# A change to a kernel

A Trainium2 kernel in raw Bass. Each change is traced through the code before it is run; then its result is given, and at the end why.

## The inputs

From the reference program:

~~~python
D_MODEL = 1024
BATCH = 1
SEQ = 512
DEPTH = 1
DEC_BATCH = 8
DEC_SEQ = 4
PAST_LEN = 4096
PAGE_SIZE = 128
N_BRANCH = 4
BRANCH_W = D_MODEL // N_BRANCH
GDN_H = 4
GDN_DK = 64
GDN_DV = BRANCH_W // GDN_H
HG_H = 4
HG_DK = 64
HG_DV = BRANCH_W // HG_H
SSD_H = 8
SSD_P = BRANCH_W // SSD_H
SSD_N = 64
SSD_G = 2
ML_H = 4
ML_DK = 64
ML_DV = BRANCH_W // ML_H
CONV_K = 4
CHUNK = 64
D_FF = -(-8 * D_MODEL // (3 * 256)) * 256
EPS = 1e-6
NEG = -1e30
GDN_CONV_W = 2 * GDN_H * GDN_DK + GDN_H * GDN_DV
SSD_CONV_W = SSD_H * SSD_P + 2 * SSD_G * SSD_N
IN_SPLITS = (GDN_CONV_W, GDN_H * GDN_DV, GDN_H, GDN_H,
             HG_H * HG_DK, HG_H * HG_DK, HG_H * HG_DV, HG_H * HG_DV,
             SSD_H * SSD_P, SSD_CONV_W, SSD_H,
             ML_H * ML_DK, ML_H * ML_DK, ML_H * ML_DV, ML_H * ML_DV, ML_H, ML_H,
             N_BRANCH * D_MODEL)
kernel_name = 'hybrid_gdn_hgrn2_ssd_mlstm_step'
~~~

The reference program's inputs, by name, type and shape:

~~~text
x_prompt: float32 [1, 512, 1024]
x_sample: float32 [8, 4, 1024]
c_prompt: float32 [1, 1024]
c_sample: float32 [8, 1024]
state_gdn: float32 [1, 8, 4, 64, 64]
state_gdn_conv: float32 [1, 8, 3, 768]
state_hgrn: float32 [1, 8, 4, 64, 64]
state_ssd: float32 [1, 8, 8, 64, 32]
state_ssd_conv: float32 [1, 8, 3, 512]
state_mlstm_c: float32 [1, 8, 4, 64, 64]
state_mlstm_n: float32 [1, 8, 4, 64]
state_mlstm_m: float32 [1, 8, 4]
ada_w: float32 [1, 1024, 6144]
ada_b: float32 [1, 6144]
norm1_w: float32 [1, 1024]
norm2_w: float32 [1, 1024]
w_in: float32 [1, 1024, 7960]
gdn_conv_w: float32 [1, 4, 768]
gdn_conv_b: float32 [1, 768]
gdn_a_log: float32 [1, 4]
gdn_dt_bias: float32 [1, 4]
gdn_norm_w: float32 [1, 64]
hg_lb_logits: float32 [1, 256]
hg_norm_w: float32 [1, 64]
ssd_conv_w: float32 [1, 4, 512]
ssd_conv_b: float32 [1, 512]
ssd_a_log: float32 [1, 8]
ssd_dt_bias: float32 [1, 8]
ssd_d: float32 [1, 8]
ssd_norm_w: float32 [1, 256]
ml_b_i: float32 [1, 4]
ml_b_f: float32 [1, 4]
ml_norm_w: float32 [1, 64]
w_branch: float32 [1, 4, 256, 1024]
w_out: float32 [1, 1024, 1024]
ffn_w_in: float32 [1, 1024, 5632]
ffn_w_out: float32 [1, 2816, 1024]
final_norm_w: float32 [1024]
~~~

## The kernel

This version passes the check below. Parts that the changes do not touch are left out, as marked.

~~~python
from contextlib import ExitStack
import numpy as np
import concourse.bass as bass
from concourse import mybir
F32 = mybir.dt.float32
F32R = mybir.dt.float32r
U32 = mybir.dt.uint32
ALU = mybir.AluOpType
ACT = mybir.ActivationFunctionType
AX = mybir.AxisListType
P = 128
# ... lines 12 to 18 stand in the diff
HN = TA // 2
NT = T // P
FF = 2816
KF = FF // P
DK = 64
EPS = 1e-6
BIG = 1e30
# ... lines 26 to 32 stand in the diff
BR = [GV, GV + 1, HI, HI + 1, SX, SX + 1, MV, MV + 1]
CONV_G, CONV_S = [0, 1, 2, 3, 4, 5], [18, 19, 20, 21]
R_G, R_S, R_M, NR, R_I, R_B = 4, 32, 64, 96, 96, 100
T_G, T_S, T_M, NCOL = 0, 4, 12, 16
LEVELS = [1, 2, 4, 8, 16, 32]
Y_BANK = [6, 0, 2, 6, 0]
# ... lines 39 to 45 stand in the diff
M_FFA = M_WOUT + KD
M_FFB = M_FFA + 2 * KF
# ... lines 48 to 72 left out
class Chain:
    def __init__(self, sem, stages):
        self.sem, self.stages = sem, stages
        self.at = {(t, name): n for n, (t, name, _) in enumerate(stages)}
    def begin(self, eng, t, name):
        n = self.at[(t, name)]
        if n:
            eng.wait_ge(self.sem, n)
    def after(self, eng, t, name):
        eng.wait_ge(self.sem, self.at[(t, name)] + 1)
# ... lines 83 to 145 left out
def levels_of(t):
    return range(len(LEVELS)) if t < NT else range(2)
# ... lines 148 to 160 stand in the diff
for _u, (_kind, _v) in enumerate(SEQUENCE):
    for _part in {"mix": (2, 3), "ada": (1,), "turn": (0,)}[_kind]:
        _bank = _part % 2 if _kind == "mix" else 0 if _kind == "ada" else 1
        BANK_FREE[(_u, _bank)] = _used.get(_bank, 0)
# ... lines 165 to 167 left out
ADA_READ = {v: RESULT[(u, 1)] + 1 for u, (kind, v) in enumerate(SEQUENCE) if kind == "ada"}
TILE_DONE = [RESULT[(u, 3)] + 1 for u, (kind, v) in enumerate(SEQUENCE) if kind == "mix"]
READ_OF = {g: (u, part) for (u, part), g in RESULT.items()}
def units_through(f):
    return TILE_DONE[2 * MIX_ORDER.index(f // 2) + f % 2]
NEEDS = {
# ... lines 174 to 176 left out
    ("h", PRE, "h_lb2"): [("s", PRE, "s_w")],
    ("s", PRE, "s_tail"): [("x", units_through(21))],
# ... lines 179 to 184 stand in the diff
         "h_b": 2.2, "h_g": 3.0, "h_ls": 2.6, "h_ln": 2.6, "h_silu": 3.0, "s_rb": 3.0, "g_y": 1.7, "s_w": 6.1, "s_whi": 1.1, "s_wlo": 1.3,
         "g_tail": 1.8, "g_silu": 0.8, "s_silu": 0.8,
         "g_tokens": 1.2, "g_rows": 1.6, "g_rowsc": 1.7, "g_bcast": 1.0, "g_decay": 0.66, "g_kk": 0.9, "g_first": 0.8, "g_t1": 0.65, "g_x": 1.0, "g_xc": 0.65,
         "g_sk": 1.2, "g_skc": 1.2, "g_u": 0.45, "g_out": 0.8, "g_outc00": 0.8, "g_outc10": 0.5, "g_outc01": 1.3, "g_outc11": 1.3,
# ... lines 189 to 192 left out
SAMPLE_COSTS = {"g_tokens": 0.9, "g_scale": 1.3, "g_bcast": 0.4, "g_diff": 0.7, "g_decay": 0.34, "g_kk": 0.5, "g_lower": 1.0,
                "g_first": 0.4, "g_t1": 0.3, "g_x": 0.5, "g_xc": 0.3, "g_y": 0.5, "g_upd": 0.8, "g_qk": 0.5, "g_aq": 0.3,
                "g_sk": 0.5, "g_skc": 0.25, "g_u": 2.2, "g_uc": 0.5, "g_ut": 0.4, "g_utc": 3.3, "g_out": 2.2, "g_outc": 0.6,
# ... lines 196 to 198 left out
                "s_outc": 3.0, "s_state": 2.0, "s_statec": 3.5, "m_tok": 0.9, "m_scale": 2.6, "m_bcast": 0.5, "m_diff": 0.7,
                "m_decay": 0.34, "m_qk": 0.5, "m_att": 0.6, "m_out": 4.2, "m_outc": 0.8, "m_den": 0.5, "m_denc": 4.5,
                "m_state": 2.0, "m_statec": 2.7, "m_norm": 0.4, "m_normc": 0.5}
def cost(name, engine, t=0):
    tables = (SAMPLE_COSTS, COSTS) if t == NT else (COSTS,)
    for table in tables:
        for k in range(len(name), 2, -1):
            if name[:k] in table:
                return table[name[:k]]
    return COST[engine]
def shared_order(chains):
    free = {"pe": 0.0, "dve": 0.0, "act": 0.0}
    at = {c: 0 for c in chains}
    when = {}
    ready = {c: 0.0 for c in chains}
    out, unit, part_, evac = [], 0, 0, []
    mix_tiles = [u for u, (kind, _) in enumerate(SEQUENCE) if kind == "mix"]
    split, stage_ = 1, 0
    for e in range(2):
        when[("lo", 0, e)] = 0.0
    left = {c: sum(cost(name, eng, t) + 0.1 for t, name, eng in stages) for c, stages in chains.items()}
    while unit < UNITS or any(at[c] < len(chains[c]) for c in chains):
        best = None
        for c in chains:
            if at[c] >= len(chains[c]):
                continue
            t, name, eng = chains[c][at[c]]
            needs = [when.get(("x", n[1]) if n[0] == "x" else n) for n in NEEDS.get((c, t, name), [])]
            if None in needs:
                continue
            start = max([free[eng], ready[c]] + needs)
            rank = start - WEIGHT * left[c]
            if best is None or rank < best_rank - 1e-9:
                best, best_rank = (start, c, t, name, eng), rank
        if evac:
# ... lines 234 to 245 stand in the diff
            kind, v = SEQUENCE[unit]
            bank = part_ % 2 if kind == "mix" else 0 if kind == "ada" else 1
            needs = [("x", BANK_FREE[(unit, bank)])] if BANK_FREE[(unit, bank)] else []
            if kind == "turn":
# ... lines 250 to 257 stand in the diff
        if c == "x" and name == "read":
            free[eng] = start + 0.5
            when[("x", t + 1)] = free[eng]
            evac.pop(0)
        elif c == "x" and eng != "pe":
            free[eng] = start + 0.7
            when[(name[:2], split, stage_ // 2)] = free[eng] + 0.1
            stage_ += 1
            if stage_ == 4:
                split, stage_ = split + 1, 0
        elif c == "x":
            kind, v = SEQUENCE[t]
            free[eng] = start + {"mix": 1.55, "ada": 0.9, "turn": 0.9}[kind]
            if kind == "mix" and part_ % 2:
                when[("half", v, part_ // 2)] = free[eng] + 0.1
            if (unit, part_) in RESULT:
                evac.append((free[eng] + 0.1, RESULT[(unit, part_)]))
# ... lines 275 to 277 left out
        else:
            free[eng] = start + cost(name, eng, t)
            ready[c] = free[eng] + 0.1
            when[(c, t, name)] = ready[c]
            at[c] += 1
            left[c] -= cost(name, eng, t) + 0.1
        out.append((c, t, name, eng))
# ... lines 285 to 287 left out
def trunk(nc, A, O):
    ctx = ExitStack()
    with ctx:
        ctx.enter_context(nc.allow_non_contiguous_dma(reason="state vectors, a few KB"))
        def sb(name, shape):
            return ctx.enter_context(nc.sbuf_tensor(name, shape, F32))
        def sem(name):
            return ctx.enter_context(nc.semaphore(name))
        ps = ctx.enter_context(nc.psum_tensor("ps", [P, 8, 512], F32))
# ... lines 297 to 321 left out
        twice = [("ring", [P, R, SLOT]),
                 ("hT", [P, KD, TA]),
                 ("pj", [P, 30, TA]),
                 ("scr", [P, SCR]),
                 ("high", [P, KD, TA])]
        guards = [nc.sbuf_tensor(name, shape, F32) for name, shape in twice]
        ring, hT, pj, scr, _ = (g.__enter__() for g in guards)
        for g in reversed(guards):
            g.__exit__(None, None, None)
        ring_parts, hT_parts, pj_parts, scr_parts, h_hi = (ctx.enter_context(nc.sbuf_tensor(name + "_parts", shape, F32R)) for name, shape in twice)
        x_out = nc.dram_tensor("x_scratch", [P, KD * TA], F32, kind="Internal").ap()
        def part(at, n):
            return scr[:, at:at + n]
        ada_rows = part(4744, 2048)
        cT = part(C0 - 256, KD * 32).rearrange("p (k b) -> p k b", b=32)
# ... lines 337 to 349 stand in the diff
        g_acc, g_hist, g_spad, g_tail = part(0, 1088), part(1088, 768), part(1856, 336), part(2192, 768)
        bD, bKd, bV, bQ, bDen = part(B0, 512), part(B0 + 2048, 512), part(B0 + 2560, 256), part(B0 + 2816, 512), part(B0 + 1536, 256)
        S_s1 = part(B0 + 512, P).rearrange("k (j v) -> k j v", j=4)
# ... lines 353 to 362 stand in the diff
        w_hi, w_lo = ([scr_parts[:, B0 + (2 * e + q) * PIECE:B0 + (2 * e + q + 1) * PIECE] for e in range(2)] for q in range(2))
        def mix_weights(i, e):
            n, c = load_of[("mixer", i // 2)], i % 2
            return (b[:, n % R, :].rearrange("p (k c) -> p k c", k=KD)[:, 4 * e:4 * e + 4, c * P:(c + 1) * P] for b in (ring, ring_parts))
        def mix_hi(e):
            return wx_hi[:, e, :].rearrange("p (k c) -> p k c", c=P)
        m_hi = [pj_parts[:, f, :] for f in MERGED_HI]
        m_lo = [pj_parts[:, f, :] for f in MERGED]
        f_hi = [pj_parts[:, i, :] for i in range(8)] + [h_hi[:, i, :] for i in range(8)] + [h_lo[:, i, :] for i in range(KF - 16)]
        f_lo = [pj_parts[:, 8 + i, :] for i in range(KF)]
# ... lines 373 to 375 left out
        gates = [pj[:, f, :] for f in GBUF] + [Er[:, :], Vr[:, :]]
        def piece(m):
            if m < M_GATE:
                n, e = first["z"] + m // 2, m % 2
                return n, ring[:, n % R, :].rearrange("p (k c) -> p k c", k=KD)[:, :, e * P:(e + 1) * P]
            if m < M_WOUT:
                n, e = first["gate"] + (m - M_GATE) // 2, m % 2
# ... lines 383 to 404 left out
        d_q = {n: sem(f"d_q_{n}") for n in ("gdn", "hgrn", "ssd", "mlstm")}
# ... lines 406 to 408 left out
        w_split_hi, w_split = sem("w_split_hi"), sem("w_split")
        w_done = sem("w_done")
        gate_read = sem("gate_read")
# ... lines 412 to 414 left out
        z_ready = sem("z_ready")
        q_out = {n: sem(f"q_out_{n}") for n in ("ssd", "gdn", "hgrn", "mlstm")}
# ... lines 417 to 425 left out
        x_done, x_read = sem("x_done"), sem("x_read")
# ... lines 427 to 436 left out
        gdn = Chain(gdn_s, [s for t in (PRE, *PAIRS) for s in gdn_stages(t)])
        hgrn = Chain(hgrn_s, [s for t in (PRE, *PAIRS) for s in hgrn_stages(t)])
        rest = Chain(rest_s, [s for t in (PRE, *tiles) for s in ssd_stages(t)] + [s for t in tiles for s in mlstm_stages(t)])
# ... lines 440 to 448 left out
        for kind, count in phases:
            first[kind] = n
            n += count
        counts = dict(phases)
        window, last_unit, load_of = [("ada1", n) for n in range(8)], {}, {}
        for u, (kind, v) in enumerate(SEQUENCE):
            if kind == "mix" and v % 2 == 0:
                load_of[("mixer", v // 2)] = len(window)
                window.append(("mixer", v // 2))
            if kind == "mix":
                last_unit[("mixer", v // 2)] = RESULT[(u, 3)]
            if kind == "ada":
                for e in range(2):
                    load_of[("ada2", 2 * v + e)] = len(window)
                    window.append(("ada2", 2 * v + e))
                    last_unit[("ada2", 2 * v + e)] = RESULT[(u, 1)]
        tiles_before = {"wout": 0, "ffa": 8, "ffb": 30}
        def landed(eng, slot, n):
            if isinstance(n, int):
                eng.wait_ge(w_in_slot[slot], 32 * (n // R + 1))
            else:
                eng.wait_ge(w_in_slot[slot], n * (32 // R) + (32 - slot * (32 // R)))
        block = ctx.enter_context(nc.Block())
        @block.sync
        def _(sp):
# ... lines 474 to 480 left out
            def load(kind, slot, idx):
                full = ring[:, slot, :]
                if kind in ("ada1", "ada2", "mixer", "z", "wout"):
                    src = kp({"ada1": "ada_w", "ada2": "ada_w", "mixer": "w_in", "z": "w_in", "wout": "w_out"}[kind])
                    if kind in ("mixer", "z"):
                        c0 = GROUP_COLS[(MIX_ORDER if kind == "mixer" else Z_ORDER)[idx]]
# ... lines 487 to 521 left out
            for idx in range(counts["ada1"]):
# ... lines 523 to 530 left out
            for at, name, c in ((R_G, "gdn_dt_bias", 0), (R_S, "ssd_dt_bias", 0), (R_M, "ml_b_f", 0),
                                (R_G, "gdn_a_log", 1), (R_S, "ssd_a_log", 1), (R_M, "ml_b_i", 2)):
# ... lines 533 to 539 stand in the diff
                if held == "ada1":
                    sp.wait_ge(w_used, hidx + 1)
                else:
                    sp.wait_ge(x_done, last_unit[(held, hidx)] + 1)
                load(kind, n % R, idx)
                if n == 11:
                    pre.after(sp, 0, "xc7")
                    sp.dma_start(x_out, part(0, KD * TA)).then_inc(d_xout, 16)
                    sp.dma_start(s_hist[0:3 * NB, :], A["state_ssd_conv"][0].rearrange("b k c -> (b k) c")).then_inc(d_hist, 16)
                    pre.after(sp, 0, "norm1")
                    sp.wait_ge(d_xout, 16)
                    sp.dma_start(g_hist[0:3 * NB, :], A["state_gdn_conv"][0].rearrange("b k c -> (b k) c")).then_inc(d_hist, 16)
                if n == 14:
                    for p in range(2):
                        for q in range(2):
                            at, h = slice(q * DK, (q + 1) * DK), 2 * p + q
                            for Qx, name, d in ((Q_g, "state_gdn", "gdn"), (Q_h, "state_hgrn", "hgrn")):
                                sp.dma_start(Qx[at, p], A[name][0, :, h].rearrange("b k v -> k b v")).then_inc(d_q[d], 16)
                            sp.dma_start(Q_n[at, p, :], A["state_mlstm_n"][0, :, h].rearrange("b k -> k b")).then_inc(d_q["mlstm"], 16)
# ... lines 559 to 565 stand in the diff
            stored_at = [0]
            def store(dst, src):
# ... lines 568 to 573 left out
            def qheads(dst, S, name):
                for p in range(2):
                    for q in range(2):
                        sp.dma_start(dst[:, 2 * p + q].rearrange("b k v -> k b v"), S[q * DK:(q + 1) * DK, p]).then_inc(q_out[name], 16)
            def lift_weights(d):
# ... lines 579 to 585 stand in the diff
                    store(O[5][0, 0, 4 * g + j], S_s[g * DK:(g + 1) * DK, j])
            hgrn.after(sp, NT, "h_statec")
# ... lines 588 to 590 left out
            gdn.after(sp, NT, "g_statec")
            qheads(O[10][0], Q_g, "gdn")
            heads(O[2][0, 0], S_g)
            rest.after(sp, NT, "m_normc")
            lift_weights(1)
            qheads(O[15][0], Q_c, "mlstm")
# ... lines 597 to 599 left out
                    store(O[16][0, :, 2 * p + q].rearrange("b k -> k b"), Q_n[q * DK:(q + 1) * DK, p, :])
                    store(O[8][0, 0, 2 * p + q].unsqueeze(1), S_n[q * DK:(q + 1) * DK, p, 0:1])
# ... lines 602 to 608 stand in the diff
                if idx >= 8 and idx % 2 == 0:
                    lift_weights(idx // 2 - 2)
            for idx in range(R):
                sp.wait_ge(w_split, M_GATE + 2 * (counts["gate"] - R + idx) + 2)
# ... lines 613 to 615 left out
            for idx in range(R):
                sp.wait_ge(w_split, M_WOUT + 2 * idx + 2)
                load("ffa", slot_of("ffa", idx), idx)
            with sp.Fori(0, 4) as i:
                for r in range(R):
                    sp.wait_ge(w_split, i * (2 * R) + (M_FFA + 2 * r + 2))
                    load("ffa", slot_of("ffa", r), i * R + (R + r))
            for idx in range(5 * R, counts["ffa"]):
                sp.wait_ge(w_split, M_FFA + 2 * (idx - R) + 2)
                load("ffa", slot_of("ffa", idx), idx)
            for idx in range(R):
                sp.wait_ge(w_split, M_FFB - 2 * (R - idx) + 2)
                load("ffb", slot_of("ffb", idx), (idx % 2, idx // 2))
            with sp.Fori(0, 3) as i:
                for r in range(R):
                    sp.wait_ge(w_split, i * R + (M_FFB + r + 1))
# ... lines 632 to 638 left out
            for name, n in (("ssd", 8), ("gdn", 4), ("hgrn", 4), ("mlstm", 4)):
                sp.wait_ge(q_out[name], 16 * n)
# ... lines 641 to 643 left out
        def _(pool):
# ... lines 645 to 653 left out
            for chain, name, tl, po, so, d in ((gdn, "g_tailc", g_tail, O[3], O[11], d_tail_g), (rest, "s_tailc", s_tail, O[6], O[14], d_tail_s)):
                chain.after(pool, PRE, name)
# ... lines 656 to 660 left out
        def _(pe):
# ... lines 662 to 677 left out
            pre.after(pe, 0, "ctc")
# ... lines 679 to 705 left out
            def unit_part(u, part_):
# ... lines 707 to 726 left out
                else:
                    pe.wait_ge(x_read, ADA_READ[v])
                    for c in range(4):
                        last = mm(ps[:, bank, c * 9:(c + 1) * 9], rstd[:, c * P:(c + 1) * P], sum_groups)
                if (u, part_) in RESULT:
                    last.then_inc(x_done, 1)
# ... lines 733 to 756 left out
            def gdn_pe():
# ... lines 758 to 908 left out
                outputs(t, 4, lambda h: g_u[0:w, h * DK:(h + 1) * DK], D_, S_g, Q_g, qs, 0).then_inc(gdn_s, 1)
# ... lines 910 to 1024 left out
            def hgrn_pe():
# ... lines 1026 to 1031 left out
                for t in PAIRS[:-1]:
# ... lines 1033 to 1037 left out
                    for n in levels_of(t):
                        hgrn.begin(pe, t, f"h_qk{n}")
                        pair_scores(f(hQK), f(hQK)).then_inc(hgrn_s, 1)
# ... lines 1041 to 1080 left out
                for n in levels_of(t):
                    hgrn.begin(pe, t, f"h_qk{n}")
                    block_scores(t, 6, f(hQK), f(hQK)).then_inc(hgrn_s, 1)
# ... lines 1084 to 1092 left out
                outputs(t, 6, lambda h: hV[0:w, h * DK:(h + 1) * DK], hD[0:w, 0:4 * w].rearrange("m (h l) -> m h l", h=4),
                        S_h, Q_h, f(hQ), 0).then_inc(hgrn_s, 1)
                yield
                hgrn.begin(pe, t, "h_state")
                q_increments(hKd, h_Ue, 6).then_inc(hgrn_s, 1)
                yield
            def rest_pe():
# ... lines 1100 to 1120 left out
                for t in range(NT + 1):
# ... lines 1122 to 1174 left out
                    pe.wait_ge(d_q["ssd"], 128)
# ... lines 1176 to 1194 left out
                for t in range(NT + 1):
# ... lines 1196 to 1229 left out
                    else:
                        rest.begin(pe, t, "m_out")
                        pe.wait_ge(d_q["mlstm"], 128)
# ... lines 1233 to 1258 left out
            def product(m, bank, hi, lo, start=True, stop=True, at=None, tiles_split=None, tiles=act_split):
                pe.wait_ge(w_split, (m if at is None else at) + 1)
# ... lines 1261 to 1273 left out
            for k in range(M_WOUT + LAG):
                if k < M_WOUT:
                    if k >= 2:
                        pe.wait_ge(gate_read, k - 1)
# ... lines 1278 to 1364 left out
        def _(act):
            pre.begin(act, 0, "silc")
            act.wait_ge(d_c, 32)
            act.activation(ctok(pj)[0:NB + 1, :], ctok(pj)[0:NB + 1, :], ACT.Silu).then_inc(pre_s, 1)
            def ada_out(b):
                act.activation(ada_rows[:, b * 512:(b + 1) * 512], ps[:, (2, 3, 6, 7)[b], :], ACT.Copy)
            for d in range(KD):
# ... lines 1372 to 1375 left out
                act.activation(xT0[:, d, 0:T], ps[:, 0, :], ACT.Copy)
                act.activation(xT0[:, d, T:TA], ps[:, 1, 0:NS], ACT.Copy)
# ... lines 1378 to 1387 left out
            two = lambda b: b.rearrange("p (h n) -> p h n", h=2)
            rsqrt(pre, "rs1", two(rstd[:, :]), ps[:, 4:6, 0:HN], 1.0 / D)
            def weights_high(i, e):
# ... lines 1391 to 1395 left out
                elif i:
                    act.wait_ge(x_done, TILE_DONE[i - 1])
                act.activation(mix_hi(e), raw, ACT.Copy).then_inc(x_split_hi, 1)
# ... lines 1399 to 1402 left out
            act.activation(h_hi[:, :, T:TA], hT[:, :, T:TA], ACT.Copy).then_inc(h_split_hi, 1)
# ... lines 1404 to 1407 left out
            def read_group(g):
                act.wait_ge(x_done, g + 1)
                u, part_ = READ_OF[g]
# ... lines 1411 to 1416 stand in the diff
                else:
                    c0 = 16 + 4 * v
                    act.activation(mod[:, c0:c0 + 4, :].rearrange("p c b -> p (c b)"), ps[:, 1, 0:36], ACT.Copy).then_inc(x_read, 1)
            def gdn_act():
                for n, f in enumerate(CONV_G):
                    gdn.begin(act, PRE, f"g_silu{n}")
                    act.activation(pj[:, f, :], g_acc[:, 544 * (n % 2):544 * (n % 2 + 1)], ACT.Silu).then_inc(gdn_s, 1)
                    yield
                for n in range(4):
                    gdn.begin(act, PRE, f"g_l2r{n}")
                    x = part(2176 + 544 * n, TA)
                    act.activation(two(x), ps[:, 4:6, 0:HN], ACT.Ln, bias=colp[:, 3:4])
# ... lines 1429 to 1431 left out
                for t in PAIRS:
# ... lines 1433 to 1437 left out
                    act.activation(gT[0:w, 0:n4], ps[0:w, 4, 0:n4], ACT.Copy).then_inc(gdn_s, 1)
                    yield
                    for n in levels_of(t)[1:]:
                        gdn.begin(act, t, f"g_xc{n}")
                        act.activation(gX[0:w, 0:n4], ps[0:w, 4, 0:n4], ACT.Copy).then_inc(gdn_s, 1)
                        yield
                    gdn.begin(act, t, "g_skc")
                    if t < NT:
                        act.activation(g_w[:, 0:256], ps[:, 4, P:P + 256], ACT.Copy)
                        act.activation(g_sk.rearrange("k (j b x) -> k b j x", j=2, b=2),
                                       ps[:, 4:6, :].rearrange("k b (a x) -> k b a x", x=P)[:, :, 0:4:3, :], ACT.Copy)
                        act.drain().then_inc(gdn_s, 1)
                    else:
                        act.activation(g_sk[:, 0:2 * w], ps[:, 4, 0:2 * w], ACT.Copy).then_inc(gdn_s, 1)
                    yield
            def hgrn_act():
# ... lines 1454 to 1461 left out
                rest.after(act, PRE, "s_w")
                for m in range(2):
                    act.activation(kg[:, m, :], pj[:, HF + m, :], ACT.Sigmoid, scale=-1.0)
                for m in range(2):
                    act.activation(pj[:, HQ + m, :], pj[:, HQ + m, :], ACT.Silu)
                act.drain().then_inc(hgrn_s, 1)
                yield
                a_, b_ = part(C0, TA), part(C0 + 544, TA)
# ... lines 1470 to 1478 left out
                for t in PAIRS:
                    w = 2 * P if t < NT else NS
                    for n in levels_of(t):
                        hgrn.begin(act, t, f"h_dec{n}")
                        act.activation(hEf[:, 0:2 * w], hEf[:, 0:2 * w], ACT.Exp).then_inc(hgrn_s, 1)
                        yield
                    hgrn.begin(act, t, "h_dec")
                    act.activation(hQ[:, 0:2 * w].rearrange("k (p l) -> k p l", p=2), pj[:, HF:HF + 2, t * P:t * P + w], ACT.Exp)
                    act.activation(hEf[:, 0:2 * w], hEf[:, 0:2 * w], ACT.Exp)
                    act.drain().then_inc(hgrn_s, 1)
                    yield
            def rest_act():
                rest.begin(act, PRE, "s_whi")
                act.wait_ge(d_wsm, 80)
                act.activation(wsm_hi, wsm, ACT.Copy).then_inc(rest_s, 1)
# ... lines 1494 to 1497 left out
                act.activation(two(Vr[0:32, :]), ps[R_I:P, 2:4, 0:HN], ACT.Sigmoid)
# ... lines 1499 to 1512 left out
                for n, f in enumerate(CONV_S):
                    rest.begin(act, PRE, f"s_silu{n}")
                    act.activation(pj[:, f, :], s_acc[:, 544 * (n % 2):544 * (n % 2 + 1)], ACT.Silu).then_inc(rest_s, 1)
# ... lines 1516 to 1530 left out
            def high(m, at=None, n_at=None):
                n, src = piece(m)
                landed(act, n % R, n if n_at is None else n_at)
                if m >= 2:
                    act.wait_ge(w_done, (m if at is None else at) + (-1))
                hi, _ = parts(m)
                act.activation(hi, src, ACT.Copy).then_inc(w_split_hi, 1)
            rest.after(act, NT, "m_normc")
# ... lines 1539 to 1548 stand in the diff
                    act.wait_ge(lin_read, k - len(gates) + 1)
                act.activation(two(gates[k % len(gates)]), ps[:, 2 * (k % 2):2 * (k % 2) + 2, 0:HN], ACT.Sigmoid).then_inc(gate_read, 1)
# ... lines 1551 to 1564 stand in the diff
                                       scale=1.0 / (P if n == 2 else DK), bias=colp[:, 3:4])
                    act.drain().then_inc(mid_s, 1)
# ... lines 1567 to 1569 left out
            act.drain()
            for z in (GZ, GZ + 1, HG, HG + 1):
# ... lines 1572 to 1584 stand in the diff
            for j in range(KD):
                high(M_WOUT + j + 2)
            rsqrt(mid, "rs2", two(rstd[:, :]), ps[:, 4:6, 0:HN], 1.0 / D)
            act.wait_ge(normed, KD + 2)
            act.activation(h_hi[:, :, T:TA], hT[:, :, T:TA], ACT.Copy).then_inc(high_done, 1)
# ... lines 1590 to 1592 left out
            def ff_act(i, r, last=False):
                e = r % 2
                m = M_FFA + 2 * ((r + 1) % R) if not last else M_FFB
                for q in range(2):
                    at = i * 2 + (M_FFA + 2 + q)
                    high(m + q, at=at, n_at=i + (first["ffa"] + 1) if not last else None)
                    if q == 0:
                        act.wait_ge(w_done, i * 2 + (M_FFA + 1))
                        act.wait_ge(lin_read, i + (4 * KD - 1))
                        act.activation(two(pair_buf[e][:, :]), ps[:, 2 * e:2 * e + 2, 0:HN], ACT.Silu).then_inc(tile_read, 1)
# ... lines 1603 to 1606 left out
            for k in range(8):
                act.activation(f_hi[k], pj[:, 8 + k, :], ACT.Copy).then_inc(act_hi, 1)
            ff_act(KF - 1, 1, last=True)
            mid.after(act, 0, "ffac")
            for k in range(8, KF):
                act.activation(f_hi[k], pj[:, 8 + k, :], ACT.Copy).then_inc(act_hi, 1)
            with act.Fori(0, 3) as i:
                for r in range(R):
                    high(M_FFB + (2 + r) % R, at=i * R + (M_FFB + 2 + r), n_at=i * R + (first["ffb"] + 2 + r))
            for q in range(2):
                high(M_FFB + 14 + q)
            rsqrt(mid, "rs3", two(rstd[:, :]), ps[:, 4:6, 0:HN], 1.0 / D)
            mid.after(act, 0, "colc3")
# ... lines 1620 to 1624 left out
        def _(dve):
# ... lines 1626 to 1630 left out
            def ts(out, a, s1, s2, op0, op1=None):
                r = dve.tensor_scalar(out, a, s1, s2, op0, *([op1] if op1 is not None else []))
# ... lines 1633 to 1717 left out
            two = lambda b: b.rearrange("p (h n) -> p h n", h=2)
# ... lines 1719 to 1823 left out
            def hgrn_pre():
# ... lines 1825 to 1855 left out
                a_, b_ = part(C0, TA), part(C0 + 544, TA)
# ... lines 1857 to 1900 left out
            def gdn_dve():
                yield from gdn_pre()
                for t in PAIRS[:-1]:
                    c = slice(t * P, (t + 2) * P)
                    v = lambda x: x.rearrange("m (h l) -> m h l", h=8)
                    U_, L_, D_, A_ = v(gU), v(gL), v(gD), v(gAt)
                    f = lambda x: x.rearrange("k (p l) -> k p l", p=2)
                    tok = lambda x: x.rearrange("m (j h v) -> m j h v", j=2, h=4)
                    by_head = lambda kind: cols[:, t:t + 2, kind, T_G:T_G + 4].unsqueeze(3).to_broadcast([P, 2, 4, DK])
# ... lines 1910 to 1918 stand in the diff
                    done(gdn)
                    yield
# ... lines 1921 to 1935 left out
                    tt(by_q(gAt), ps[:, 4:6, 0:256], by_q(gD), MUL)
# ... lines 1937 to 1941 left out
                    yield
                    lv = levels_of(t)
# ... lines 1944 to 1950 stand in the diff
                        yield
                    yield from gdn_prompt_dve(t)
# ... lines 1953 to 1955 left out
                U_, L_, D_, A_ = v(gU), v(gL), v(gD), v(gAt)
# ... lines 1957 to 1974 left out
                tt(gAt[0:w, 0:4 * l].rearrange("m (q x) -> m q x", q=2), ps[0:w, 4:6, 0:2 * l],
# ... lines 1976 to 1981 left out
                lv = levels_of(t)
                for n in lv[1:]:
                    gdn.begin(dve, t, f"g_upd{n}")
                    dve.tensor_tensor(gU[0:w, 0:4 * l], gU[0:w, 0:4 * l], ps[0:w, 5, 0:4 * l], SUB)
                    if n != lv[-1]:
# ... lines 1987 to 2000 left out
                cp(g_u[0:w, 0:256], ps[0:w, 4, 0:256])
                spread(g_Ue, lambda h: g_u[0:w, h * DK:(h + 1) * DK], 4, DK)
# ... lines 2003 to 2014 left out
            def gdn_prompt_dve(t):
                heads = lambda x: x.rearrange("m (p q v) -> m q p v", p=2, q=2)
                for j in range(2):
                    c = slice((t + j) * P, (t + j + 1) * P)
                    for b in range(2):
                        r = half(b)
                        gdn.begin(dve, t, f"g_uc{j}{b}")
                        dve.tensor_tensor(heads(g_ub[b][r, :]), ps[r, 4:6, 0:P].rearrange("m q (p v) -> m q p v", p=2),
# ... lines 2023 to 2038 left out
            def hgrn_dve():
                yield from hgrn_pre()
                for t in PAIRS:
# ... lines 2042 to 2048 left out
                    E_ = f(hEf)
# ... lines 2050 to 2056 left out
                    dve.tensor_tensor(heads(hD), score, every(in_block(K_ID64, t)), MUL)
# ... lines 2058 to 2060 left out
                    for n in levels_of(t):
# ... lines 2062 to 2064 left out
                        out, e = pairs(f(hQK)), pairs(E_)
# ... lines 2066 to 2070 left out
                        dve.copy_predicated(heads(hD), every(in_block(K_M64 + n * DK, t).bitcast(U32)), score)
# ... lines 2072 to 2081 left out
                    if t < NT:
                        dve.tensor_copy(eH[:, :, 0:4], f(hQ)[:, :, DK - 1:2 * P:DK])
                    else:
                        keep_last(eH, f(hQ), t, w, 2)
                    dve.drain()
                    dve.tensor_tensor(f(hQ), f(hQ), pj[:, HQ:HQ + 2, c], MUL)
                    done(hgrn)
                    yield
                    hgrn.begin(dve, t, "h_tokc")
# ... lines 2091 to 2097 stand in the diff
                        states = (S_h, S_h1, S_h2, S_h3, S_h)
                        hgrn.begin(dve, t, "h_outc0")
# ... lines 2100 to 2105 left out
                        carry(S_h, S_h3, eH, 3)
# ... lines 2107 to 2115 left out
                    spread(h_Ue, lambda h: hV[0:w, h * DK:(h + 1) * DK], 4, DK)
# ... lines 2117 to 2265 left out
            gdn.after(dve, NT, "g_statec")
            hgrn.after(dve, NT, "h_statec")
            rest.after(dve, NT, "m_normc")
# ... lines 2269 to 2271 left out
            def low(m, at=None):
                _, src = piece(m)
                hi, lo = parts(m)
                dve.wait_ge(w_split_hi, (m if at is None else at) + 1)
                dve.tensor_tensor(lo, src, hi.bitcast(F32), SUB).then_inc(w_split, 1)
            for m in range(3):
                low(m)
            for n in range(4):
# ... lines 2280 to 2286 stand in the diff
                        tt(o, o, pj[:, gate_t + f, :], MUL)
                    dve.tensor_tensor(rms[n][f], o, o, MUL)
                done(mid)
                low(n + 3)
            for n in range(4):
                gate_t = (GZ, HG, SZ, MO)[n]
# ... lines 2293 to 2296 left out
                    stt(o, o, vt[:, wn:wn + 1], rms[n][f], MUL, MUL)
                low(n + 7)
# ... lines 2299 to 2305 stand in the diff
                dve.drain().then_inc(branch_ready, 1)
            low(11)
# ... lines 2308 to 2311 left out
            for k in range(4 * KD):
                if M_GATE + k + LAG + 1 < M_WOUT + 2:
                    low(M_GATE + k + LAG + 1)
                dve.wait_ge(lin_done, k + 1)
                dve.wait_ge(gate_read, M_GATE + k + 1)
                lift = ps[:, 4 + 2 * (k % 2):6 + 2 * (k % 2), 0:HN]
                gate_t = two(gates[k % len(gates)])
                out = merged_t(pj, k // 4)
                if k % 4 == 0:
                    dve.tensor_tensor(two(out), gate_t, lift, MUL).then_inc(lin_read, 1)
                    dve.drain()
                else:
                    dve.tensor_tensor(two(Rr[:, :]), gate_t, lift, MUL).then_inc(lin_read, 1)
# ... lines 2325 to 2336 left out
            def residual(pieces, d, c0):
# ... lines 2338 to 2340 left out
                n1 = T - HN
                dve.scalar_tensor_tensor(out=xT[:, d, 0:HN], in0=ps[:, 2 * par, 0:HN], scalar=gt[:, 0:1], in1=xT[:, d, 0:HN], op0=MUL, op1=ADD)
                dve.scalar_tensor_tensor(out=xT[:, d, HN:T], in0=ps[:, 2 * par + 1, 0:n1], scalar=gt[:, 0:1], in1=xT[:, d, HN:T], op0=MUL, op1=ADD)
                m = Rr[:, 0:NS].rearrange("p (b t) -> p b t", t=ND)
                tt(m, ps[:, 2 * par + 1, n1:HN].rearrange("p (b t) -> p b t", t=ND), gt[:, 1:9].unsqueeze(2).to_broadcast([P, NB, ND]), MUL)
# ... lines 2346 to 2356 left out
            mid.after(dve, 0, "rs2")
# ... lines 2358 to 2368 left out
            def ff_dve(i, r, last=False):
# ... lines 2370 to 2376 left out
                dve.tensor_tensor(two(out), two(pair_buf[e][:, :]), ps[:, 4 + 2 * e:6 + 2 * e, 0:HN], MUL).then_inc(lin_read, 1)
# ... lines 2378 to 2450 left out
~~~

## The check

Each version is built for the chip and then run in the instruction-level simulator with its race detector on. The run must end, and the outputs must be finite and agree with the reference within bounds. A version can fail by a data race, a semaphore race, a deadlock, NaN or inf, wrong values, a read of memory that it has not written, or a refusal by the build. The simulator fills memory that was never written with NaN and refuses most reads of bytes that still belong to an earlier tile.

## Change 1, to the kernel above

~~~diff
--- before.py
+++ after.py
@@ -12,7 +12,7 @@
 D = 1024
 KD = D // P
 T = 512
-B0, C0, SCR = 5632, 9216, 12672
+B0, C0, SCR = 5120, 8704, 11264
 NB, ND = 8, 4
 NS = NB * ND
 TA = T + NS
@@ -26,7 +26,9 @@
 R = 4
 SLOT = 2048
 MIX_ORDER = [0, 1, 2, 9, 10, 4, 5, 6, 11, 12, 13]
-Z_ORDER = [8, 3, 7, 14]
+EARLY = 2 * len(MIX_ORDER)
+MIX_ORDER += [8, 14]
+Z_ORDER = [3, 7]
 GROUP_COLS = [0, 256, 512, 768, 1032, 1288, 1544, 1800, 2056, 2312, 2568, 2832, 3088, 3344, 3600]
 C_GB, C_GA, C_DT, C_MI, C_MF, C_GATE = 1024, 1028, 2824, 3856, 3860, 3864
 GQ, GK, GV, GZ, HQ, HF, HI, HG, SZ, SX, SB, SC, MQ, MK, MV, MO = 0, 2, 4, 6, 8, 10, 12, 14, 16, 18, 20, 21, 22, 24, 26, 28
@@ -39,7 +41,7 @@
 MERGED, MERGED_HI = [0, 1, 2, 3, 6, 7, 8, 9], [14, 15, 16, 17, 28, 29, 4, 5]
 GBUF = [10, 11, 24, 25, 20, 21]
 Z_TILES = [2 * g + c for g in Z_ORDER for c in range(2)]
-LAG = 4
+LAG = 8
 PIECE = KF // 2 * P
 M_GATE = len(Z_TILES)
 M_WOUT = M_GATE + 4 * KD
@@ -148,13 +150,14 @@
 def blocks_of(t):
     return [slice(0, DK), slice(DK, P)] if t < NT else [slice(0, NS)]
 SEQUENCE = []
-for _n in range(2 * len(MIX_ORDER)):
+for _n in range(EARLY):
     SEQUENCE.append(("mix", _n))
     if _n >= 8 and _n % 2 == 1:
         SEQUENCE.append(("ada", _n // 2 - 4))
     if _n >= 10 and _n % 2 == 0:
         SEQUENCE.append(("turn", _n // 2 - 5))
 SEQUENCE += [("turn", 6), ("ada", 7), ("turn", 7)]
+SEQUENCE += [("mix", _n) for _n in range(EARLY, 2 * len(MIX_ORDER))]
 UNITS = len(SEQUENCE)
 PARTS = {"mix": 4, "ada": 2, "turn": 1}
 RESULT, GROUPS, BANK_FREE, _used = {}, 0, {}, {}
@@ -179,6 +182,7 @@
     ("s", 0, "m_tok"): [("x", units_through(27))],
 }
 WEIGHT = 0.003
+FILL, LOADED = 0.7, 9.0
 COST = {"pe": 1.2, "dve": 1.2, "act": 0.9}
 COSTS = {"g_scale": 2.3, "g_diff": 1.5, "g_lower": 3.0, "g_upd": 1.9, "g_uc": 0.5, "h_diag": 1.8, "h_sc": 1.1,
          "h_add": 1.8, "s_diff": 1.4, "s_att": 1.8, "s_conv": 3.6, "g_conv": 3.6, "s_ri": 4.0, "g_l2sq": 2.4, "g_l2m": 2.4,
@@ -234,12 +238,14 @@
             start = max(free["act"], evac[0][0])
             if best is None or start <= best[0]:
                 best = (start, "x", evac[0][1], "read", "act")
-        if split < len(mix_tiles):
+        late, freed = when.get(("s", NT, "s_statec")), when.get(("x", ADA_READ[6]))
+        late = max(late, freed + LOADED) if late is not None and freed is not None else None
+        if split < (EARLY if late is None else len(mix_tiles)):
             e, side = stage_ // 2, stage_ % 2
             need = ("hi", split, e) if side else ("half", split - 1, e)
             if need in when:
                 eng = "dve" if side else "act"
-                start = max(free[eng], when[need])
+                start = max(free[eng], when[need], late if split >= EARLY else 0.0)
                 if best is None or start <= best[0]:
                     best = (start, "x", split, ("lo" if side else "hi") + str(e), eng)
         if unit < UNITS:
@@ -250,8 +256,16 @@
                 needs.append(("x", ADA_READ[v]))
             if kind == "mix":
                 needs.append(("lo", v, part_ // 2))
-            known = all(n in when for n in needs)
-            start = max([free["pe"]] + [when.get(n, 0.0) for n in needs])
+            filler = kind == "mix" and v >= EARLY
+            known = all(n in when for n in needs) and not (filler and late is None)
+            start = max([free["pe"]] + [when.get(n, 0.0) for n in needs] + ([late + 4.0] if filler and late else []))
+            if filler and known:
+                for c in chains:
+                    if at[c] < len(chains[c]):
+                        t, name, eng = chains[c][at[c]]
+                        begin = max(free[eng], ready[c]) + (0.0 if eng == "pe" else cost(name, eng, t) + 0.1)
+                        if begin < start + FILL:
+                            known = False
             if known and (best is None or start < best[0]):
                 best = (start, "x", unit, f"part{part_}", "pe")
         start, c, t, name, eng = best
@@ -337,13 +351,13 @@
         xT0 = part(0, KD * TA).rearrange("p (k n) -> p k n", n=TA)
         xT = xT0
         Q_s, Q_g, Q_h, Q_c = (pj[:, f:f + 2, :].rearrange("k a n -> k (a n)")[:, 0:1024].rearrange("k (p b v) -> k p b v", p=2, b=NB)
-                              for f in Z_TILES[::2])
-        wx_hi = pj_parts[:, Z_TILES[-2]:Z_TILES[-1] + 1, :].rearrange("p a n -> p (a n)")[:, 0:1024].rearrange("p (e c) -> p e c", e=2)
+                              for f in (SZ, GZ, HG, SB))
+        wx_hi = ctx.enter_context(nc.sbuf_tensor("wx_hi", [P, 2, 512], F32R))
         vrow = part(4488, 2 * P).rearrange("p (a c) -> p a c", a=2)
         wsm = part(C0, KD * P).rearrange("p (k r) -> p k r", k=KD)
         wsm_lo, wsm_hi = (scr_parts[:, at:at + KD * P].rearrange("p (k r) -> p k r", k=KD) for at in (C0, C0 + KD * P))
         gT, gU, gX, gL, gD, gAt, g_vb, g_kn, g_kd, g_qs = (part(512 * n, 512) for n in range(10))
-        g_u, g_u1 = part(5120, 256), part(5376, 256)
+        g_u, g_u1 = gAt[:, 0:256], gAt[:, 256:512]
         g_kb, g_w, g_sk = gX, gX, gT
         g_ub = (g_u, g_u1)
         g_Ue = part(0, 2048)
@@ -353,10 +367,11 @@
         S_cn1 = part(B0 + 640, 256).rearrange("k (s p v) -> k s p v", s=2, p=2)
         b_Ue = part(B0, 2048)
         s_acc, s_spad, s_tail, s_hist = part(B0, 1088), part(B0 + 1088, 224), part(B0 + 1312, 512), part(B0 + 2720, 512)
-        hD, hQK, hEf, hQ = (part(C0 + 512 * n, 512) for n in range(4))
-        hKdV = part(C0 + 2048, 1024)
-        S_h1, S_h2, S_h3 = (part(C0 + 3072 + P * n, P).rearrange("k (p v) -> k p v", p=2) for n in range(3))
-        hKd, hV = hKdV[:, 0:256], hKdV[:, 256:512]
+        hD, hQ, hQK, hEf = (part(C0 + 512 * n, 512) for n in range(4))
+        hKdV = part(C0 + 1024, 1024)
+        S_h1, S_h2, S_h3 = (part(C0 + 2048 + P * n, P).rearrange("k (p v) -> k p v", p=2) for n in range(3))
+        hKdV_s = part(C0 + 2048, 512)
+        hKd, hV = hKdV_s[:, 0:256], hKdV_s[:, 256:512]
         h_Ue = part(C0, 2048)
         hrow2 = part(C0 + 1600, 512)
         h_lo = hT_parts[:, :, :]
@@ -533,7 +548,7 @@
                 w = A[name].shape[1]
                 sp.dma_start(colp[at:at + w, c:c + 1], A[name].rearrange("o h -> h o")).then_inc(d_row, 16)
             sp.dma_start(hrow[64:68, 0:NB * 5:5], A["state_mlstm_m"][0].rearrange("b h -> h b")).then_inc(d_st, 16)
-            loads = window + [("z", n) for n in range(R)]
+            loads = window + [("z", n) for n in range(counts["z"])]
             for n in range(8, len(loads)):
                 kind, idx = loads[n]
                 held, hidx = loads[n - R]
@@ -559,7 +574,7 @@
                     for g in range(2):
                         for j in range(4):
                             sp.dma_start(Qs(Q_s)[g * DK:(g + 1) * DK, j], A["state_ssd"][0, :, 4 * g + j].rearrange("b n v -> n b v")).then_inc(d_q["ssd"], 16)
-            sp.wait_ge(x_done, TILE_DONE[-1])
+            rest.after(sp, NT, "s_statec")
             for p in range(2):
                 for q in range(2):
                     sp.dma_start(Q_c[q * DK:(q + 1) * DK, p], A["state_mlstm_c"][0, :, 2 * p + q].rearrange("b k v -> k b v")).then_inc(d_q["mlstm"], 16)
@@ -579,7 +594,6 @@
                 if d >= 2:
                     sp.wait_ge(lin_done, 4 * (d - 1))
                 sp.dma_start(wb_slot[d % 2], A["w_branch"][0].rearrange("n (k p) c -> p (n k) c", p=P)[:, :, d * P:(d + 1) * P]).then_inc(d_wb[d % 2], 16)
-            rest.after(sp, NT, "s_statec")
             for g in range(2):
                 for j in range(4):
                     sp.dma_start(O[13][0, :, 4 * g + j].rearrange("b n v -> n b v"), Qs(Q_s)[g * DK:(g + 1) * DK, j]).then_inc(q_out["ssd"], 16)
@@ -602,7 +616,10 @@
             store(O[9][0].rearrange("o h -> h o"), MTr[R_M:R_M + 4, T - 1:T])
             store(O[17][0].rearrange("b h -> h b"), MTr[R_M:R_M + 4, T + ND - 1:TA:ND])
             for idx in range(counts["gate"]):
-                sp.wait_ge(w_split, 2 * idx + 2)
+                if idx < 2:
+                    sp.wait_ge(x_done, TILE_DONE[EARLY + 2 * idx + 1])
+                else:
+                    sp.wait_ge(w_split, 2 * idx - 2)
                 load("gate", slot_of("gate", idx), idx)
                 if idx == 7:
                     sp.dma_start(part(0, KD * TA), x_out).then_inc(d_xin, 16)
@@ -1411,6 +1428,8 @@
                 kind, v = SEQUENCE[u]
                 if kind == "mix":
                     f, h = 2 * MIX_ORDER[v // 2] + v % 2, part_ % 2
+                    if f == SZ:
+                        act.wait_ge(q_out["ssd"], 128)
                     act.activation(pj[:, f, h * HN:(h + 1) * HN], ps[:, h, 0:HN], ACT.Copy).then_inc(x_read, 1)
                 elif kind == "ada":
                     act.activation(rstd[:, 0:512], ps[:, 0, :], ACT.Copy).then_inc(x_read, 1)
@@ -1539,10 +1558,10 @@
             high(0)
             hgrn.after(act, NT, "h_statec")
             high(1)
-            def z_out(m, func):
+            def z_out(m):
                 act.wait_ge(w_done, m + 1)
-                act.wait_ge(*((q_out["ssd"], 128), (q_out["gdn"], 64), (q_out["hgrn"], 64), (q_out["mlstm"], 64))[m // 2])
-                act.activation(two(pj[:, Z_TILES[m], :]), ps[:, 2 * (m % 2):2 * (m % 2) + 2, 0:HN], func).then_inc(gate_read, 1)
+                act.wait_ge(q_out[("gdn", "hgrn")[m // 2]], 64)
+                act.activation(two(pj[:, Z_TILES[m], :]), ps[:, 2 * (m % 2):2 * (m % 2) + 2, 0:HN], ACT.Copy).then_inc(gate_read, 1)
             def gate_out(k):
                 act.wait_ge(w_done, M_GATE + k + 1)
                 if k >= len(gates):
@@ -1551,14 +1570,16 @@
             def merged_high(d):
                 act.wait_ge(merged, d + 1)
                 act.activation(m_hi[d], merged_t(pj, d), ACT.Copy).then_inc(act_hi, 1)
-            for m in range(2):
-                high(m + 2)
-                z_out(m, ACT.Silu)
-            for m in range(2, M_GATE):
+            for z in (SZ, SZ + 1):
+                act.activation(pj[:, z, :], pj[:, z, :], ACT.Silu).then_inc(z_ready, 1)
+            for m in range(M_GATE + 2):
                 n = m - 2
                 high(m + 2)
-                z_out(m, ACT.Copy)
-                if n < 4:
+                if m < M_GATE:
+                    z_out(m)
+                else:
+                    gate_out(m - M_GATE)
+                if n >= 0:
                     mid.begin(act, 0, f"o_rs{n}")
                     for f in range(2):
                         act.activation(two(rms[n][f]), ps[:, 4 + 2 * f:6 + 2 * f, 0:HN], ACT.Ln,
@@ -1572,13 +1593,17 @@
                 act.activation(pj[:, z, :], pj[:, z, :], ACT.Silu).then_inc(z_ready, 1)
             for z in (MO, MO + 1):
                 act.activation(pj[:, z, :], pj[:, z, :], ACT.Sigmoid).then_inc(z_ready, 1)
-            for k in range(4 * KD):
+            for k in range(2, 4 * KD):
+                if k == GBUF.index(SB):
+                    act.wait_ge(q_out["mlstm"], 64)
                 if k == len(GBUF):
                     act.wait_ge(branch_ready, 1)
                 high(M_GATE + k + 2)
                 gate_out(k)
                 if k >= LAG + 4 and (k - LAG) % 4 == 0 and k < 4 * KD - 3:
                     merged_high((k - LAG) // 4 - 1)
+            for d in range((4 * KD - 4 - LAG) // 4, 6):
+                merged_high(d)
             act.wait_ge(lin_done, 4 * KD - 3)
             merged_high(6)
             merged_high(7)
@@ -1910,9 +1935,6 @@
                     by_q = lambda x: x.rearrange("m (q x) -> m q x", q=2)
                     m8_ = lambda n: in_block(K_M64 + n * DK, t).unsqueeze(1).to_broadcast([P, 8, DK])
                     gdn.begin(dve, t, "g_scale")
-                    if t == 0:
-                        dve.memset(g_ub[0][DK:P, :], 0.0)
-                        dve.memset(g_ub[1][0:DK, :], 0.0)
                     dve.tensor_tensor(tok(g_vb), tok(ps[:, 5, :]), by_head(2), MUL)
                     dve.tensor_tensor(tok(g_kn), tok(ps[:, 4, :]), by_head(3), MUL)
                     dve.tensor_tensor(tok(g_kd), tok(ps[:, 4, :]), by_head(1), MUL)
@@ -1944,7 +1966,10 @@
                     for n in lv[1:]:
                         gdn.begin(dve, t, f"g_upd{n}")
                         dve.tensor_tensor(gU, gU, ps[:, 5, :], SUB)
-                        if n != lv[-1]:
+                        if n == lv[-1]:
+                            dve.memset(g_ub[0][DK:P, :], 0.0)
+                            dve.memset(g_ub[1][0:DK, :], 0.0)
+                        else:
                             dve.tensor_tensor(gT, gT, ps[:, 4, :], SUB)
                             dve.tensor_tensor(L_, A_, m8_(n + 1), MUL)
                         done(gdn)
@@ -2091,7 +2116,7 @@
                     if t < NT:
                         dve.tensor_copy(hKdV.rearrange("m (j x) -> m j x", j=2), ps[:, 6:8, :])
                     else:
-                        dve.tensor_copy(hKdV[0:m, 0:512], ps[0:m, 6, :])
+                        dve.tensor_copy(hKdV_s[0:m, :], ps[0:m, 6, :])
                     done(hgrn)
                     yield
                     if t < NT:
@@ -2280,7 +2305,7 @@
                 gate_t = (GZ, HG, SZ, MO)[n]
                 mid.begin(dve, 0, f"o_sq{n}")
                 if n == 2:
-                    dve.wait_ge(gate_read, 2)
+                    dve.wait_ge(z_ready, 2)
                 for f in range(2):
                     o = pj[:, BR[2 * n + f], :]
                     if n == 2:
@@ -2299,7 +2324,7 @@
             for n in range(4):
                 gate_t = (GZ, HG, SZ, MO)[n]
                 if n != 2:
-                    dve.wait_ge(z_ready, (2, 4, 4, 6)[n])
+                    dve.wait_ge(z_ready, (4, 6, 2, 8)[n])
                     for f in range(2):
                         o = pj[:, BR[2 * n + f], :]
                         tt(o, o, pj[:, gate_t + f, :], MUL)
~~~

### Trace

1. Inventory, in diff order.
- Scratch: `B0, C0, SCR` become 5120, 8704, 11264.
- `MIX_ORDER` gains groups 8 and 14 (13 groups). `EARLY` = 22, `Z_ORDER` = [3, 7], `LAG` = 8, so `M_GATE` = 4 and `M_WOUT` = 36.
- `SEQUENCE` appends mix 22..25 after `("turn", 7)`. `shared_order` delays them until `late`.
- `Q_s, Q_g, Q_h, Q_c` sit in pj 16, 6, 14, 20. `wx_hi` gets its own tensor.
- `g_u, g_u1` move into `gAt`. `hKdV` moves onto `hQK`/`hEf`, and `hKdV_s` is new.
- SP: z loads, the `s_statec` wait and the gate load waits change.
- ACT: the SZ read wait, `z_out`, the gate order and `merged_high` change.
- DVE: the memsets move and the `z_ready` counts change.

2. Scratch space. `wx_hi` adds 4096 bytes per partition and `scr` loses 1408*4 = 5632, so the total falls. gdn's ten buffers end at 5120 = `B0`. C0-B0 stays 3584. `w_hi`/`w_lo` end at 5120+4*1408 = 10752. `wsm_hi` ends at 8704+2048 = 10752. `hKdV_s` ends at 8704+2560 = 11264, exactly `SCR`. `ada_rows` (4744..6792) now reaches B0+1672, so into `s_tail` at B0+1312. Old B0 already lay under its tail, and the visible hist DMA follows `pre.after(sp, 0, "norm1")`. The s_tail write itself is in left-out lines. The definitions of `wb_slot` and `rms` are also left out, so their places cannot be summed.

3. `g_u` inside `gAt`. Who reads `gAt` late? The visible reader is `dve.tensor_tensor(L_, A_, m8_(n + 1), MUL)`, last at n = 4. At n = 5 the memsets write the zero halves, then `done(gdn)`. `g_uc{j}{b}` writes only the rows `half(b)`, so the zeros survive both j. The next pair rewrites `gAt` whole and clears it again at its own n = 5. In the sample tile `cp(g_u[0:w, 0:256], ...)` comes after the levels. `g_Ue` covers 0..2048 and `g_u` starts at 2560, so the spread does not overlap itself.

4. hgrn buffers. In the prompt `hKdV` is 9728..10752, over `hQK` and `hEf`. `h_tokc` writes it from banks 6 and 7 after the chain stage of the transposes. hD and hQ, which the outputs read, lie below. For the sample, `h_Ue` is 8704..10752 while `hV` is 11008..11264, clear of it. `hKdV_s` reuses `S_h1..S_h3`, whose last value went out through `carry(S_h, S_h3, eH, 3)` in an earlier stage.

5. Ring loads. The window has 8 + 13 + 16 = 37 entries. Mixer 11 and 12 are 35 and 36, z is 37 and 38, gate starts at 39 as before. Entry 35 replaces 31 and 36 replaces 32, both ada v = 6, which is what `ADA_READ[6]` models. 37 and 38 replace 33 and 34, ada v = 7, before mix 22 in `SEQUENCE`. Gate idx 0 and 1 replace 35 and 36: waits on `TILE_DONE[23]` and `TILE_DONE[25]` match. Gate idx 2 replaces z 0 (m = 0, 1): `w_split` 2. Idx 4 replaces gate 0 (m = 4, 5): `w_split` 6. Idx 15: 28, for m = 26, 27. All agree.

6. Can the late tiles deadlock? ACT's split of tile 22 needs load 35, hence `x_done` for ada 6. `late` is known only once that read is ordered and `s_statec` is placed. `read_group` for f = 16 waits `q_out["ssd"]` 128. SP stores Q_s after the load loop (last wait ada 7) and `rest.after(sp, NT, "s_statec")`, both ahead of tile 22 in every engine's list. Eight DMAs at 16 give 128. The loop in `shared_order` may hold a filler back, but then an unfinished chain stage remains as candidate, and NEEDS reaches only early tiles in the visible lines.

7. Q_c in pj 20, 21. SP waits `s_statec` before loading, and SSD was the reader of SB and SC. `m_out` waits `d_q["mlstm"]` 128, i.e. four Q_n and four Q_c DMAs. Gate 4 writes pj 20: `GBUF.index(SB)` = 4, wait 64, four stores. SP reaches those without needing ACT's gates. wx_hi no longer shares pj 28, so writing MO early hits nothing seen.

8. ACT's first loop. m = 0: `high(2)`, z 0. m = 3: `high(5)`, z 3, `o_rs1`. m = 4: `high(6)`, gate 0, `o_rs2`. m = 5: `high(7)`, gate 1, `o_rs3`. Then k = 2 issues `high(8)`. No piece is skipped. At k = 6 ACT waits `branch_ready` before `high(12)`. DVE has only lows up to 10 before that, and `high(10)` was issued at k = 4. Could gate 0, now at `w_done` 5, clobber something? It writes pj 10, HF, after `h_statec` and `m_normc`. MK is 24 and 25 and is likewise finished. A hidden `rms` there would be the danger.

9. SZ read after write on ACT. Silu reads pj 16, 17, written by `read_group`. Tiles 24 and 25 reuse banks 0 and 1, so PE waits on those reads and ACT waits PE's later `x_done`. That orders it. MO comes after `act.drain()`. `z_ready` now counts SZ 2, GZ 4, HG 6, MO 8, and the DVE tuple (4, 6, 2, 8) and the wait of 2 fit.

10. The LAG of 8. There are eight gate buffers. `gate_out(k)` waits `lin_read` k-7, i.e. lift k-8, which at the PE falls in step k+4, the same step as gate k's product. PE reaches it needing gates only to k-2, so the cycle does not close. DVE's lift k-8 needs `low(k+5)`, and `high(k+5)` was issued at ACT k-1. First `low` in the loop: 4+8+1 = 13, as before. Last: 37 at k = 24, with `high(37)` at k = 31, which needs product 35 and gate 31's predecessors only. SP's `lift_weights(2)` at idx 8 wants lin_done 4, i.e. step 15, while loads reach m = 21. At idx 14, lin_done 16 is step 27 with loads to m = 33.

11. `merged_high`: k = 12, 16, 20, 24, 28 give d = 0..4. The new loop `range(5, 6)` gives d = 5, then 6 and 7. At k = 12, `merged` 1 needs lift 3 (step 15, gate 11 already out, `low(16)` from `high(16)` at k = 10). Order and count stay at eight.

12. Weighing. Ring, semaphore counts, buffers and lag all agree by hand. The riskiest new access is the Q_c load and gate write on pj 20 and 21, closed by `rest.after(sp, NT, "s_statec")` and `act.wait_ge(q_out["mlstm"], 64)`. What is left is hidden placement of `rms` and `wb_slot`. The forecast is a pass.

Verdict before the run: it passes the check (chance of passing: 75 in 100).

### Result

The version passed the check. It also gave the right result on a Trainium2 chip.

## Why change 1 passed

A near version deadlocked:

~~~text
DeadlockException: Deadlock detected!
simulate(): machine quiescent with 8 timeline(s) still parked — deadlock:
  Core 0: ACT waits for SP, SP waits for PE, PE waits for ACT.
  The program has branches, so an instruction said to be still to come may never run.
  Core 0: ACT is stuck at I-9197 (EventSemaphore, just before kernel.py:1414): w_in_slot3 (Sem148) is 256 and must be >= 288. SP I-215 (DMACopy, kernel.py:505) would add 16, but SP is stuck at it; 21 more instructions would add to it.
[cut]
~~~

From that version to this one:

~~~diff
--- before.py
+++ after.py
@@ -183,5 +183,5 @@
 }
 WEIGHT = 0.003
-FILL = 0.7
+FILL, LOADED = 0.7, 9.0
 COST = {"pe": 1.2, "dve": 1.2, "act": 0.9}
 COSTS = {"g_scale": 2.3, "g_diff": 1.5, "g_lower": 3.0, "g_upd": 1.9, "g_uc": 0.5, "h_diag": 1.8, "h_sc": 1.1,
@@ -239,5 +239,6 @@
             if best is None or start <= best[0]:
                 best = (start, "x", evac[0][1], "read", "act")
-        late = when.get(("s", NT, "s_statec"))
+        late, freed = when.get(("s", NT, "s_statec")), when.get(("x", ADA_READ[6]))
+        late = max(late, freed + LOADED) if late is not None and freed is not None else None
         if split < (EARLY if late is None else len(mix_tiles)):
             e, side = stage_ // 2, stage_ % 2
~~~

The easiest place to break is ACT's split of tile 22. Entry 35 of the ring window, mixer 11, must have landed first. `loads[n - R]` makes entry 35 replace entry 31, ada2 piece 12, so SP waits on `x_done` for ada 6.

The near version took `late` from `s_statec` alone. `shared_order` could then put the split in ACT's list ahead of work that PE needs before it finishes ada 6.

Its message fits. By `32 * (n // R + 1)`, slot 3 at 288 is n = 35, and 256 is what entry 31 left. ACT waits for SP's load, SP waits for PE, and PE waits for ACT. The exact PE wait is not printed; likely it is an ACT stage or read queued behind the split.

Now `late` is None until `("x", ADA_READ[6])` is in `when`. No tile from `EARLY` on is split before ACT's read of ada 6, whose `x_done` frees entry 31. The list order alone breaks the cycle. `LOADED` = 9.0 only shifts modelled times so that ACT is less likely to stall on the DMA. The rule comes from the code and the message: each engine runs its list in order, so a wait may stand in a list only if nothing it depends on is queued behind it.

The trace in hindsight. The forecast was right. Steps 5 and 6 decided it: entry 35 replaces entry 31, ada 6, and the split comes after that read.

Step 6 claims more than the printed lines show in "both ahead of tile 22 in every engine's list": for ACT's split, `late` requires only `s_statec` and `ADA_READ[6]`; no printed line puts ada 7 before it. The forecast does not need that, since entry 35 waits only for ada 6 and the SZ read comes after PE's tile 22, which follows ada 7.

Step 12 ranked pj 20 and 21 as riskiest, while the near version broke at the load for tile 22. Steps 2 and 8 left the places of `wb_slot` and `rms` to left-out lines; the result shows no fault from them in this run. Step 2 is also wrong about the history DMAs: only the one into `g_hist` follows `pre.after(sp, 0, "norm1")`. The one into `s_hist` follows only `pre.after(sp, 0, "xc7")`, but it starts at B0+2720 = 7840, past the end of `ada_rows` at 6792.

To carry over. When matmul tiles are moved late in a merged issue order and their weights share a ring, find the entry each late load replaces, and check that the order model makes the engine that waits for the load come after the work that frees that entry.
